# A change to a kernel

A Trainium2 kernel in Tile for eight cores. Each change is traced through the code before it is run; then its result is given, and at the end why.

## The reference

~~~python
import jax, jax.numpy as jnp
from jax import lax
import numpy as np
D_MODEL = 1024
BATCH = 1
SEQ = 512
DEPTH = 1
N_META = 16
CHUNK = 128
PAD = CHUNK - N_META
RET_HEADS = 4
RET_DK = D_MODEL // RET_HEADS
RET_DV = 2 * RET_DK
SB_HEADS = D_MODEL // 64
SB_DH = 64
D_FF = -(-8 * D_MODEL // (3 * 256)) * 256
ROPE_BASE = 10000.0
NORM_EPS = 1e-6
GN_EPS = 1e-5
PROJ_SPLIT = (
    RET_HEADS * RET_DK,
    RET_HEADS * RET_DK,
    RET_HEADS * RET_DV,
    RET_HEADS * RET_DV,
    SB_HEADS * SB_DH,
    SB_HEADS * SB_DH,
    SB_HEADS * SB_DH,
    D_MODEL,
    D_MODEL,
)
PROJ_WIDTH = sum(PROJ_SPLIT)
kernel_name = "hybrid_retention_stickbreaking_block"
def rmsnorm(x, g):
    xf = x.astype(jnp.float32)
    y = xf * lax.rsqrt(jnp.mean(xf * xf, axis=-1, keepdims=True) + NORM_EPS)
    return (y * g.astype(jnp.float32)).astype(x.dtype)
def rotary(x, pos):
    half = x.shape[-1] // 2
    inv = ROPE_BASE ** (-jnp.arange(half, dtype=jnp.float32) / half)
    ang = pos[:, None] * inv[None, :]
    cos, sin = jnp.cos(ang), jnp.sin(ang)
    x1, x2 = x[..., :half], x[..., half:]
    return jnp.concatenate([x1 * cos - x2 * sin, x1 * sin + x2 * cos], axis=-1)
def retention_chunkwise(q, k, v):
    B, H, Lp, dk = q.shape
    dv = v.shape[-1]
    n = Lp // CHUNK
    log_g = jnp.log1p(-(2.0 ** (-5.0 - jnp.arange(H, dtype=jnp.float32))))
    idx = jnp.arange(CHUNK, dtype=jnp.float32)
    diff = idx[:, None] - idx[None, :]
    decay = jnp.where(diff >= 0, jnp.exp(log_g[:, None, None] * jnp.maximum(diff, 0.0)), 0.0)
    zeta = jnp.exp(log_g[:, None] * (CHUNK - 1.0 - idx))[:, :, None]
    xi = jnp.exp(log_g[:, None] * (idx + 1.0))[:, :, None]
    g_chunk = jnp.exp(log_g * CHUNK)[:, None, None]
    qc = q.reshape(B, H, n, CHUNK, dk)
    kc = k.reshape(B, H, n, CHUNK, dk)
    vc = v.reshape(B, H, n, CHUNK, dv)
    scores = jnp.einsum('bhncd,bhnsd->bhncs', qc, kc) * decay[:, None]
    inner = jnp.einsum('bhncs,bhnse->bhnce', scores, vc)
    def step(state, inp):
        q_i, k_i, v_i = inp
        cross = jnp.einsum('bhcd,bhde->bhce', q_i, state) * xi
        state = g_chunk * state + jnp.einsum('bhsd,bhse->bhde', k_i, v_i * zeta)
        return state, cross
    s0 = jnp.zeros((B, H, dk, dv), jnp.float32)
    _, cross = lax.scan(step, s0, (qc.transpose(2, 0, 1, 3, 4), kc.transpose(2, 0, 1, 3, 4), vc.transpose(2, 0, 1, 3, 4)))
    out = inner + cross.transpose(1, 2, 0, 3, 4)
    return out.reshape(B, H, Lp, dv)
def head_groupnorm(y):
    mu = jnp.mean(y, axis=-1, keepdims=True)
    var = jnp.mean(jnp.square(y - mu), axis=-1, keepdims=True)
    return (y - mu) * lax.rsqrt(var + GN_EPS)
def stick_breaking(q, k, v):
    Lp, d = q.shape[2], q.shape[3]
    scale = d ** -0.5
    outs = []
    for i in range(Lp // CHUNK):
        lk = (i + 1) * CHUNK
        q_blk = q[:, :, i * CHUNK:lk]
        k_pre, v_pre = k[:, :, :lk], v[:, :, :lk]
        z = jnp.einsum('bhtd,bhsd->bhts', q_blk, k_pre) * scale
        t_pos = i * CHUNK + jnp.arange(CHUNK)
        s_pos = jnp.arange(lk)
        valid = (s_pos[None, :] < t_pos[:, None]) & (s_pos[None, :] >= PAD)
        log_not = jnp.where(valid, jax.nn.log_sigmoid(-z), 0.0)
        after = lax.cumsum(log_not, axis=3, reverse=True) - log_not
        a = jnp.where(valid, jnp.exp(jax.nn.log_sigmoid(z) + after), 0.0)
        outs.append(jnp.einsum('bhts,bhse->bhte', a, v_pre))
    return jnp.concatenate(outs, axis=2)
def hybrid_mixer(hn, w_in, w_ret_out, w_sb_out, w_out):
    B, L, _ = hn.shape
    dtype = hn.dtype
    proj = hn @ w_in
    rq, rk, rv, rg, sq, sk, sv, ga, gb = jnp.split(proj, list(np.cumsum(PROJ_SPLIT)[:-1]), axis=-1)
    def heads(t, h):
        t = t.reshape(B, L, h, -1).transpose(0, 2, 1, 3).astype(jnp.float32)
        return jnp.pad(t, ((0, 0), (0, 0), (PAD, 0), (0, 0)))
    def merge_heads(t):
        t = t[:, :, PAD:]
        return t.transpose(0, 2, 1, 3).reshape(B, L, -1)
    pos = jnp.arange(L + PAD, dtype=jnp.float32) - PAD
    q_r = rotary(heads(rq, RET_HEADS), pos) * (RET_DK ** -0.5)
    k_r = rotary(heads(rk, RET_HEADS), pos)
    y_ret = head_groupnorm(retention_chunkwise(q_r, k_r, heads(rv, RET_HEADS)))
    y_ret = (jax.nn.silu(rg.astype(jnp.float32)) * merge_heads(y_ret)).astype(dtype) @ w_ret_out
    y_sb = merge_heads(stick_breaking(heads(sq, SB_HEADS), heads(sk, SB_HEADS), heads(sv, SB_HEADS)))
    y_sb = y_sb.astype(dtype) @ w_sb_out
    merged = jax.nn.sigmoid(ga) * y_ret + jax.nn.sigmoid(gb) * y_sb
    return merged @ w_out
def swiglu(hn, w_ffn_in, w_ffn_out):
    a, b = jnp.split(hn @ w_ffn_in, 2, axis=-1)
    return (jax.nn.silu(a) * b) @ w_ffn_out
def setup_float32(seed: int = 0) -> dict:
    key = jax.random.key(0)
    ks = jax.random.split(key, 12)
    f32 = jnp.float32
    nrm = lambda k, shape, fan: jax.random.normal(k, shape, f32) * (fan ** -0.5)
    gain = lambda k: 1.0 + 0.02 * jax.random.normal(k, (DEPTH, D_MODEL), f32)
    return {
        "x": jax.random.normal(ks[0], (BATCH, SEQ, D_MODEL), f32),
        "meta_tokens": jax.random.normal(ks[1], (N_META, D_MODEL), f32),
        "w_in": nrm(ks[2], (DEPTH, D_MODEL, PROJ_WIDTH), D_MODEL),
        "w_ret_out": nrm(ks[3], (DEPTH, RET_HEADS * RET_DV, D_MODEL), RET_HEADS * RET_DV),
        "w_sb_out": nrm(ks[4], (DEPTH, SB_HEADS * SB_DH, D_MODEL), SB_HEADS * SB_DH),
        "w_out": nrm(ks[5], (DEPTH, D_MODEL, D_MODEL), D_MODEL),
        "w_ffn_in": nrm(ks[6], (DEPTH, D_MODEL, 2 * D_FF), D_MODEL),
        "w_ffn_out": nrm(ks[7], (DEPTH, D_FF, D_MODEL), D_FF),
        "norm_mix_pre": gain(ks[8]),
        "norm_mix_post": gain(ks[9]),
        "norm_ffn_pre": gain(ks[10]),
        "norm_ffn_post": gain(ks[11]),
    }
def reference_float32(x, meta_tokens, w_in, w_ret_out, w_sb_out, w_out, w_ffn_in, w_ffn_out,
              norm_mix_pre, norm_mix_post, norm_ffn_pre, norm_ffn_post):
    B = x.shape[0]
    meta = jnp.broadcast_to(meta_tokens.astype(x.dtype)[None], (B, N_META, x.shape[-1]))
    h = jnp.concatenate([meta, x], axis=1)
    for l in range(DEPTH):
        mix = hybrid_mixer(rmsnorm(h, norm_mix_pre[l]), w_in[l], w_ret_out[l], w_sb_out[l], w_out[l])
        h = h + rmsnorm(mix, norm_mix_post[l])
        ff = swiglu(rmsnorm(h, norm_ffn_pre[l]), w_ffn_in[l], w_ffn_out[l])
        h = h + rmsnorm(ff, norm_ffn_post[l])
    return h[:, N_META:]
_drawn_inputs = setup_float32
def setup_float32(seed=0):
    import zlib
    import numpy as np
    out = dict(_drawn_inputs(seed))
    spreads = {}
    factors = {'norm_mix_post': 3.466, 'norm_ffn_pre': 3.518, 'norm_ffn_post': 4.904}
    for name, (base, spread) in spreads.items():
        noise = np.random.default_rng([zlib.crc32(name.encode()), seed]).standard_normal(out[name].shape)
        drawn = base * np.exp(spread * noise) if base else spread * noise
        out[name] = __import__('jax').numpy.asarray(drawn.astype(out[name].dtype))
    for name, factor in factors.items():
        out[name] = (out[name] * factor).astype(out[name].dtype)
    return out
def setup_inputs():
    return {k: jnp.asarray(v).astype(jnp.bfloat16) for k, v in setup_float32(0).items()}
def reference(**inputs):
    out = reference_float32(**{k: v.astype(jnp.float32) for k, v in inputs.items()})
    return jax.tree.map(lambda v: v.astype(jnp.bfloat16), out)
~~~

## The kernel

This version passes the check below. Lines that stand in the diff are not repeated here, as marked.

~~~python
import numpy as np
import ml_dtypes
from concourse import mybir, bass
AF = mybir.ActivationFunctionType
ALU = mybir.AluOpType
BF = mybir.dt.bfloat16
F32 = mybir.dt.float32
ALL = [list(range(8))]
NEG = -1.0e30
def input_shard_spec():
    return {}
def _tables():
    bf = ml_dtypes.bfloat16
    half = 128
    inv = 10000.0 ** (-np.arange(half, dtype=np.float64) / half)
    pos = np.concatenate([np.arange(512) + 16, np.arange(16)]).astype(np.float64)
    ang = inv[:, None] * pos[None, :]
    rot = np.concatenate([np.cos(ang), np.sin(ang)], axis=1)
    decay = np.zeros((4, 128, 1024))
    s = np.arange(128)[:, None].astype(np.float64)
    t = np.arange(512)[None, :].astype(np.float64)
    for h in range(4):
        lg = np.log1p(-(2.0 ** (-5.0 - h)))
        decay[h, :, :512] = np.where(t >= s, np.exp(lg * np.maximum(t - s, 0)), 0.0) / 16.0
        decay[h, :16, 512:] = np.exp(lg * (16 + t - s[:16])) / 16.0
    i = np.arange(128)
    ident = np.eye(128)
    tri = -(i[:, None] >= i[None, :]).astype(np.float64)
    ones = -np.ones((128, 128))
    mask = np.where(i[:, None] >= i[None, :], NEG, 0.0)
    pair = (i[:, None] % 64 == i[None, :] % 64).astype(np.float64)
# ... lines 32 to 46 stand in the diff
    w_in = ins["w_in"]
    import contextlib
    with contextlib.ExitStack() as es:
# ... lines 50 to 59 stand in the diff
            return ps.tile(list(shape), dt, name="bank", tag="bank")
# ... lines 61 to 74 stand in the diff
        gpre = T([128, 8], BF, "gpre")
        nc.scalar.dma_start(out=gpre[:], in_=ins["norm_mix_pre"][0, :].rearrange("(k p) -> p k", p=128))
        def wload(name, col0, n, mult):
            t = T([128, 8, n], BF, name)
            load(out=t[:], in_=w_in[0, :, bass.ds(mult * n + col0, n)].rearrange("(k p) c -> p k c", p=128))
            return t
        w_sq = wload("w_sq", 6144, 128, pid)
        w_sk = wload("w_sk", 7168, 128, pid)
        w_sv = wload("w_sv", 8192, 128, pid)
        w_rk = wload("w_rk", 1024, 256, head)
        w_rq = wload("w_rq", 0, 256, head)
        rot = T([128, 2, 528], BF, "rot")
        load(out=rot[:], in_=rot_d[:, :].rearrange("p (a t) -> p a t", a=2))
        w_rv = wload("w_rv", 2048, 256, pid)
        dec = T([128, 2, 512], BF, "dec")
        load(out=dec[:], in_=decay_d[bass.ds(head, 1), :, :].rearrange("o p (a t) -> p (o a) t", a=2))
# ... lines 91 to 104 stand in the diff
        for h in range(2):
            load(out=xo[64 * h:64 * h + 64, :], in_=x[0, bass.ds(pid * 64, 64), 512 * h:512 * h + 512])
            load(out=gmp[64 * h:64 * h + 64, :], in_=ins["norm_mix_post"][0:1, 512 * h:512 * h + 512].to_broadcast([64, 512]))
# ... lines 108 to 149 stand in the diff
                nc.tensor.matmul(b[:], lhsT=w[:, k, lo:lo + 128], rhs=hnT[:, k, 0:512], start=k == 0, stop=k == 7)
            m = None
            if with_meta:
                m = P((128, 16))
# ... lines 154 to 185 stand in the diff
            return 16 if j == 0 else 128
# ... lines 187 to 198 stand in the diff
        def zmm(group, tiles, final):
            todo = [(t, e) for t, i in zip(tiles, group) for e in banks[i]]
            todo.sort(key=lambda te: te[1][2])
            for t, (h, j, lo) in todo:
                n = 512 - q0(j)
                k0 = 128 * (j - 1)
                nc.tensor.matmul(t[:, lo:lo + n], lhsT=skT[64 * h:64 * h + 64, k0:k0 + 128], rhs=sqT[64 * h:64 * h + 64, q0(j):512], start=lo == 0, stop=False)
            for t, (h, j, lo) in todo:
                nc.tensor.matmul(t[:, lo:lo + 128], lhsT=ident, rhs=mask, start=False, stop=final and (lo > 0 or j != 2))
        def soft(group):
            tiles = [P() for _ in group]
            zmm(group, tiles, True)
            for t, i in zip(tiles, group):
                nc.scalar.activation(sp[:, i, 0:wide[i]], t[:, 0:wide[i]], AF.Softplus)
        def zmeta(stop):
            t = P()
            nc.tensor.matmul(t[:64, :], lhsT=skm[:], rhs=sqT[:], start=True, stop=stop)
            return t
        soft((0, 1))
        soft((2, 3))
# ... lines 219 to 230 stand in the diff
        for h in range(2):
            for dst, j, src in ((r3, 3, None), (r2, 2, r3), (r1, 1, r2)):
                a0, a1 = q0(j), q0(j) + 128
                nc.gpsimd.tensor_copy(dst[:, h, a0:a1], view(sp, h, j, a0, a1))
                other = view(sp, h, 4, 384, 512) if src is None else src[:, h, a1:512]
                nc.vector.tensor_tensor(dst[:, h, a1:512], view(sp, h, j, a1, 512), other, op=ALU.add)
        def attn(group):
            tiles = [P() for _ in group]
            zmm(group, tiles, False)
            for t, i in zip(tiles, group):
                for h, j, lo in banks[i]:
                    n = 512 - q0(j)
                    nc.tensor.matmul(t[:, lo:lo + n], lhsT=tri, rhs=sp[:, i, lo:lo + n], start=False, stop=j == 4)
                    if j < 4:
                        src, t0 = {1: (r2, 128), 2: (r3, 256), 3: (None, 384)}[j]
                        rhs = view(sp, h, 4, 384, 512) if src is None else src[:, h, t0:512]
                        nc.tensor.matmul(t[:, lo + t0 - q0(j):lo + n], lhsT=nones, rhs=rhs, start=False, stop=j != 2)
                nc.scalar.activation(aT[:, i, 0:wide[i]], t[:, 0:wide[i]], AF.Exp)
        def attn_meta():
            t = zmeta(False)
            nc.tensor.matmul(t[:64, :], lhsT=trim, rhs=sp[:64, 6, :], start=False, stop=False)
            for h in range(2):
                nc.tensor.matmul(t[:64, :], lhsT=nonem[h], rhs=r1[:, h, :], start=False, stop=h == 1)
            nc.scalar.activation(aT[:64, 6, :], t[:64, :], AF.Exp)
        kraw = T([128, 2, 528], BF, "kraw")
        qraw = T([128, 2, 512], BF, "qraw")
        def rkp(i):
            b, m = projT(w_rk, 128 * i, True)
            nc.scalar.activation(kraw[:, i, 0:512], b[:], AF.Copy)
            nc.vector.tensor_copy(kraw[:, i, 512:528], m[:])
        def rqp(i):
            b, _ = projT(w_rq, 128 * i)
            nc.scalar.activation(qraw[:, i, :], b[:], AF.Copy)
        def rotate(raw, n, name):
            tcos = T([128, 2, n], BF, name + "c")
            tsin = T([128, 2, n], BF, name + "s")
            o = T([128, 2, n], BF, name)
            nc.vector.tensor_tensor(tcos[:], raw[:], rot[:, 0:1, 0:n].to_broadcast([128, 2, n]), op=ALU.mult)
            nc.vector.tensor_tensor(tsin[:], raw[:], rot[:, 1:2, 0:n].to_broadcast([128, 2, n]), op=ALU.mult)
            nc.vector.tensor_tensor(o[:, 0, :], tcos[:, 0, :], tsin[:, 1, :], op=ALU.subtract)
            nc.vector.tensor_tensor(o[:, 1, :], tcos[:, 1, :], tsin[:, 0, :], op=ALU.add)
            return o
        rkp(0)
        rkp(1)
        attn((0, 1))
        kr = rotate(kraw, 528, "kr")
        rqp(0)
        attn((2, 3))
        rqp(1)
# ... lines 280 to 293 stand in the diff
            for h in range(2):
                nc.tensor.matmul(yb[64 * h:64 * h + 64, q0(j):512], lhsT=sv[:, j, 64 * h:64 * h + 64],
# ... lines 296 to 308 stand in the diff
            bank = P()
            for j in (jj for jj in (0, 1, 2, 4, 3) if slot[jj][0] == bk):
                lo, n, r = slot[j][1], 512 - q0(j), nrow(j)
                k0 = 512 if j == 0 else 128 * (j - 1)
                for i in range(2):
                    nc.tensor.matmul(bank[:r, lo:lo + n], lhsT=kr[:, i, k0:k0 + r], rhs=qr[:, i, q0(j):512], start=i == 0, stop=i == 1)
# ... lines 315 to 391 stand in the diff
            rs = T([128, 1], F32, "rs" + tag)
            nc.scalar.activation(junk[:, :512], src, AF.Square, accum_out=ss[:])
            b = P((128, 1))
            nc.tensor.matmul(b[:], lhsT=pairm[:], rhs=ss[:], start=True, stop=True)
            nc.vector.tensor_scalar(ms[:], b[:], 1.0 / 1024, eps, op0=ALU.mult, op1=ALU.add)
            nc.gpsimd.tensor_tensor(rs[:], ms[:], nhalf[:, 0:1], op=ALU.pow)
            return rs
        def post(src, g, resid, out, tag):
            tmp = T([128, 512], F32, "tmp" + tag)
            rs = pair_rstd(src, 4e-6, tag)
            nc.vector.scalar_tensor_tensor(tmp[:], src, rs[:, 0:1], g, op0=ALU.mult, op1=ALU.mult)
            nc.vector.tensor_tensor(out, tmp[:], resid, op=ALU.add)
# ... lines 404 to 410 stand in the diff
        hn2 = T([128, 512], BF, "hn2")
        nc.vector.tensor_scalar(hn2[:], h1[:], rs2[:, 0:1], None, op0=ALU.mult)
        pt = P((128, 4, 128), BF)
        for j in range(4):
            nc.tensor.transpose(pt[:, j, :], hn2[:, 128 * j:128 * j + 128], ident)
        h2T = T([128, 2, 4, 64], BF, "h2T")
        nc.vector.tensor_tensor(h2T[:].rearrange("p h j t -> p j h t"), pt[:].rearrange("p j (h t) -> p j h t", h=2),
                                gffn[:].rearrange("p (h j) -> p j h", h=2).unsqueeze(3).to_broadcast([128, 4, 2, 64]), op=ALU.mult)
        h2all = T([128, 8, 8, 64], BF, "h2all")
        with tc.collective(replica_groups=ALL, shared_outs=[h2all[:]], sems=1) as cc:
# ... lines 421 to 426 stand in the diff
        tha = T([128, 3, 512], BF, "tha")
        sa = T([128, 3, 512], BF, "sa")
        nc.gpsimd.memset(act[96:128, 2, :], 0.0)
        for b3 in range(3):
            n = 128 if b3 < 2 else 96
            ba = P()
            bb = P()
            for w, b in ((w_fa, ba), (w_fb, bb)):
                for k in range(8):
                    nc.tensor.matmul(b[:n, :], lhsT=w[:, k, 128 * b3:128 * b3 + n], rhs=h2all[:, :, k, :], start=k == 0, stop=k == 7)
            nc.scalar.activation(tha[:n, b3, :], ba[:n, :], AF.Tanh, scale=0.5)
            nc.vector.scalar_tensor_tensor(sa[:n, b3, :], tha[:n, b3, :], 1.0, ba[:n, :], op0=ALU.add, op1=ALU.mult)
            nc.vector.tensor_tensor(act[:n, b3, :], sa[:n, b3, :], bb[:n, :], op=ALU.mult)
        aall = T([128, 8, 3, 64], BF, "aall")
        with tc.collective(replica_groups=ALL, shared_outs=[aall[:]], sems=1) as cc:
            i = cc.remote_dma_broadcast_einops(aall[:], act[:].rearrange("p b (s f) -> p b s f", s=8), remote_sem=cc.sems[0], rearrange="R p b S f -> S p R b f")
            cc.wait_inc(cc.sems[0], i, acquire=[aall[:]])
        bf_ = P()
        for b3 in range(3):
            n = 128 if b3 < 2 else 96
            for r in range(8):
                for h in range(2):
                    nc.tensor.matmul(bf_[64 * h:64 * h + 64, :], lhsT=aall[:n, r, b3, :], rhs=w_fo[b3][:n, r, 512 * h:512 * h + 512],
                                     start=r == 0 and b3 == 0, stop=r == 7 and b3 == 2)
        res = T([128, 512], BF, "res")
        post(bf_[:], gfp[:], h1[:], res[:], "p3")
        rall = T([128, 8, 512], BF, "rall")
        with tc.collective(replica_groups=ALL, shared_outs=[rall[:]], sems=1) as cc:
            i = cc.remote_dma_broadcast_einops(rall[:], res[:], remote_sem=cc.sems[0], repeat="R p f -> S p R f")
            cc.wait_inc(cc.sems[0], i, acquire=[rall[:]])
        ov = outs[0][0].rearrange("(r t) (h c) -> h t r c", t=64, h=2)
        for h in range(2):
            (nc.sync if h == 0 else nc.scalar).dma_start(out=ov[h], in_=rall[64 * h:64 * h + 64, :, :])
~~~

## The check

Each version is built for the chip and then run in the instruction-level simulator with its race detector on. The run must end, and the outputs must be finite and agree with the reference within bounds. A version can fail by a data race, a semaphore race, a deadlock, NaN or inf, wrong values, a read of memory that it has not written, or a refusal by the build. The simulator fills memory that was never written with NaN and refuses most reads of bytes that still belong to an earlier tile. Tile gives a tile its slot at its first write; tiles of one tag take their slots in the order in which the code first writes them, while other ready work may be reordered; a deadlock over slots is found when the kernel is built. The race detector takes semaphore waits and drains, with what follows from them, as order. Queue order serves between TensorE's matmuls and transposes, except in the row-tile case below; on another engine it does not order a compute instruction's write after an earlier compute instruction's read, whatever the distance. It also counts as data races, when nothing orders them, two engines on one PSUM bank and 32-partition quadrant, reads included; two matmuls from different row tiles of one tiling mode into one bank and quadrant; and two Pool instructions in which different Q7 cores both read or both write the same 16 partitions, the cores being counted from each operand's start partition. A wait on an engine's compute instruction covers its earlier compute instructions. Most reads of SBUF or PSUM bytes last written under another tensor's name are refused, padding included.

## Change 1, to the kernel above

~~~diff
--- before.py
+++ after.py
@@ -32,15 +32,14 @@
     seg = lambda n: np.concatenate([np.full((n, 16), v) for v in (1, 0, 2, 0)], axis=1)
     trim = np.zeros((128, 64))
     trim[0:16, 0:16] = trim[32:48, 32:48] = tri[:16, :16]
-    mats = np.concatenate([ident, tri, ones, mask, trim, -1.0 * (seg(128) == 1), -1.0 * (seg(128) == 2), np.zeros((128, 64))], axis=1)
-    return rot.astype(bf), decay.astype(bf), mats.astype(bf), pair.astype(np.float32)
+    mats = np.concatenate([ident, tri, ones, mask, trim, -1.0 * (seg(128) == 1), -1.0 * (seg(128) == 2), np.zeros((128, 64)), pair], axis=1)
+    return rot.astype(bf), decay.astype(bf), mats.astype(bf)
 def kernel(tc, ins, outs):
     nc = tc.nc
-    rot_np, decay_np, mats_np, pair_np = _tables()
+    rot_np, decay_np, mats_np = _tables()
     rot_d = nc.inline_tensor(rot_np, name="rot_tab")
     decay_d = nc.inline_tensor(decay_np, name="decay_tab")
     mats_d = nc.inline_tensor(mats_np, name="mats_tab")
-    pair_d = nc.inline_tensor(pair_np, name="pair_tab")
     pid = nc.sync.partition_id()
     head = pid // 2
     x, meta = ins["x"], ins["meta_tokens"]
@@ -50,10 +49,10 @@
         es.enter_context(tc.manual_schedule(engines={mybir.EngineType.PE}))
         pool = es.enter_context(tc.sbuf_pool(name="sb", bufs=1))
         ps = es.enter_context(tc.psum_pool(name="ps", bufs=8))
-        tags = {"tg": "kraw", "h1": "qraw", "xs": "t0", "ysall": "t0", "sp": "t1", "rall": "t1", "aT": "t2", "h2all": "t2", "yrall": "t3", "w_fo2": "t3",
+        tags = {"rn": "w_sq", "th": "w_sq", "u": "w_sk", "sgx": "w_sk", "sgo": "w_sv", "gown": "xm", "gall": "rsb", "ysnd": "rot", "traw": "dec", "tg": "dec", "tall": "junk2", "aall": "w_rv", "w_fo1": "w_ro", "ms_": "sqT", "mg": "skT", "uT": "graw", "xs": "t0", "h2all": "t0", "w_fo2": "w_so", "hnT": "t3", "rall": "t3",
                 "w_rk": "t4", "w_fa": "t4", "w_rq": "t5", "w_fb": "t5", "r1": "t6", "tha": "t6", "r2": "t7", "sa": "t7",
-                "r3": "t8", "act": "t8", "th": "t9", "rn": "t9", "tmpp1": "ta", "tmpp3": "ta", "krc": "tb", "qrc": "tb",
-                "krs": "tc", "qrs": "tc", "xn0": "td", "xn1": "te", "xn2": "td", "xn3": "te", "xnm": "td"}
+                "r3": "t8", "act": "t8", "tmpp1": "ta", "tmpp3": "ta", "krc": "tb", "qrc": "tb",
+                "krs": "tc", "qrs": "tc", "kraw": "td", "h1": "td", "qraw": "te", "yall": "te"}
         def T(shape, dt, name):
             return pool.tile(shape, dt, name=name, tag=tags.get(name, name))
         def P(shape=(128, 512), dt=F32):
@@ -61,14 +60,16 @@
         load = nc.sync.dma_start
         def after(ld, other):
             tc.add_manual_dep(ld.ins, other.ins.name, mybir.DependencyInfo(mybir.DependencyClass.Sync, mybir.DependencyReason.DATA), reason="load after exchange")
-        mats = T([128, 6, 128], BF, "mats")
+        mats = T([128, 7, 128], BF, "mats")
         xs = T([128, 4, 1024], BF, "xs")
         load(out=xs[:, 0, :], in_=x[0, 0:128, :])
-        nc.scalar.dma_start(out=mats[:], in_=mats_d[:, :].rearrange("p (a b) -> p a b", a=6))
+        nc.scalar.dma_start(out=mats[:], in_=mats_d[:, :].rearrange("p (a b) -> p a b", a=7))
         for c in range(1, 4):
             load(out=xs[:, c, :], in_=x[0, 128 * c:128 * (c + 1), :])
-        xm = T([16, 1024], BF, "xm")
-        load(out=xm[:], in_=meta[:, :])
+        xm = T([48, 1024], BF, "xm")
+        nc.gpsimd.memset(xm[:], 0.0)
+        nc.scalar.dma_start(out=xm[0:16, :], in_=meta[:, :])
+        nc.scalar.dma_start(out=xm[32:48, :], in_=meta[:, :])
         ident, tri, nones, mask = (mats[:, i, :] for i in range(4))
         trim = mats[:64, 4, 0:64]
         nonem = (mats[:, 4, 64:128], mats[:, 5, 0:64])
@@ -91,14 +92,6 @@
         w_rg = wload("w_rg", 4096, 256, pid)
         w_ga = wload("w_ga", 9216, 128, pid)
         w_gb = wload("w_gb", 10240, 128, pid)
-        w_so = T([128, 8, 128], BF, "w_so")
-        load(out=w_so[:], in_=ins["w_sb_out"][0, :, bass.ds(pid * 128, 128)].rearrange("(k p) c -> p k c", p=128))
-        w_ro = T([128, 16, 128], BF, "w_ro")
-        load(out=w_ro[:], in_=ins["w_ret_out"][0, :, bass.ds(pid * 128, 128)].rearrange("(k p) c -> p k c", p=128))
-        w_o = T([128, 8, 1024], BF, "w_o")
-        load(out=w_o[:], in_=ins["w_out"][0, :, :].rearrange("(k p) c -> p k c", p=128))
-        pairm = T([128, 128], F32, "pairm")
-        load(out=pairm[:], in_=pair_d[:, :])
         xo = T([128, 512], BF, "xo")
         gmp = T([128, 512], BF, "gmp")
         gfp = T([128, 512], BF, "gfp")
@@ -108,42 +101,54 @@
             load(out=gfp[64 * h:64 * h + 64, :], in_=ins["norm_ffn_post"][0:1, 512 * h:512 * h + 512].to_broadcast([64, 512]))
         gffn = T([128, 8], BF, "gffn")
         load(out=gffn[:], in_=ins["norm_ffn_pre"][0, :].rearrange("(k p) -> p k", p=128))
-        nhalf = T([128, 4], F32, "nhalf")
+        w_so = T([128, 8, 1024], BF, "w_so")
+        load(out=w_so[:], in_=ins["w_sb_out"][0].rearrange("(k p) c -> p k c", p=128))
+        w_ro = T([128, 16, 1024], BF, "w_ro")
+        for a in range(2):
+            load(out=w_ro[:, 8 * a:8 * a + 8, :], in_=ins["w_ret_out"][0, 1024 * a:1024 * a + 1024, :].rearrange("(k p) c -> p k c", p=128))
+        w_o = T([128, 8, 1024], BF, "w_o")
+        load(out=w_o[:], in_=ins["w_out"][0, :, :].rearrange("(k p) c -> p k c", p=128))
+        nhalf = T([128, 8], F32, "nhalf")
         nc.gpsimd.memset(nhalf[:], -0.5)
         hnT = T([128, 8, 560], BF, "hnT")
-        nc.gpsimd.memset(hnT[:, :, 528:544], 0.0)
         junk = T([128, 1024], BF, "junk")
         junk2 = T([128, 1024], BF, "junk2")
         gpf = T([128, 8], F32, "gpf")
         nc.vector.tensor_copy(gpf[:], gpre[:])
+        ssq = T([128, 5], F32, "ssq")
+        nc.gpsimd.memset(ssq[:], 1.0)
+        identf = T([128, 128], F32, "identf")
+        pairm = T([128, 128], F32, "pairm")
         pts = [P((128, 2, 512), BF) for _ in range(4)]
-        ptm = P((128, 8, 16), BF)
-        def prenorm(src, p, tag, eng, dst):
-            ss = T([128, 1], F32, "ss" + tag)
-            rs = T([128, 1], F32, "rs" + tag)
-            ms = T([128, 1], F32, "ms" + tag)
-            xn = T([128, 1024], BF, "xn" + tag)
+        ptm = P((128, 8, 48), BF)
+        def square(eng, src, p, c):
             if eng == "a":
-                nc.scalar.activation(junk[:p], src, AF.Square, accum_out=ss[:p])
+                nc.scalar.activation(junk[:p], src, AF.Square, accum_out=ssq[:p, c:c + 1])
             else:
-                nc.vector.scalar_tensor_tensor(junk2[:p], src, 1.0, src, op0=ALU.mult, op1=ALU.mult, accum_out=ss[:p])
-            nc.vector.tensor_scalar(ms[:p], ss[:p], 1.0 / 1024, 1e-6, op0=ALU.mult, op1=ALU.add)
-            nc.gpsimd.tensor_tensor(rs[:p], ms[:p], nhalf[:p, 0:1], op=ALU.pow)
-            nc.vector.tensor_scalar(xn[:p], src, rs[:p, 0:1], None, op0=ALU.mult)
+                nc.vector.scalar_tensor_tensor(junk2[:p], src, 1.0, src, op0=ALU.mult, op1=ALU.mult, accum_out=ssq[:p, c:c + 1])
+        for c in range(4):
             for k in range(8):
-                nc.tensor.transpose(dst(k), xn[:p, 128 * k:128 * k + 128], ident[:p, :p])
-        prenorm(xs[:, 0, :], 128, "0", "a", lambda k: pts[k // 2][:, k % 2, 0:128])
-        prenorm(xs[:, 1, :], 128, "1", "d", lambda k: pts[k // 2][:, k % 2, 128:256])
-        prenorm(xs[:, 2, :], 128, "2", "a", lambda k: pts[k // 2][:, k % 2, 256:384])
-        prenorm(xm[:], 16, "m", "a", lambda k: ptm[:, k, :])
-        prenorm(xs[:, 3, :], 128, "3", "d", lambda k: pts[k // 2][:, k % 2, 384:512])
-        for o in (512, 544):
-            nc.vector.tensor_tensor(hnT[:, :, o:o + 16], ptm[:], gpre[:].unsqueeze(2).to_broadcast([128, 8, 16]), op=ALU.mult)
+                nc.tensor.transpose(pts[k // 2][:, k % 2, 128 * c:128 * c + 128], xs[:, c, 128 * k:128 * k + 128], ident)
         for k in range(8):
-            if k % 2:
+            nc.tensor.transpose(ptm[:, k, :], xm[:, 128 * k:128 * k + 128], ident[:48, :48])
+        square("a", xs[:, 0, :], 128, 0)
+        square("d", xs[:, 1, :], 128, 1)
+        square("a", xs[:, 2, :], 128, 2)
+        for k in range(8):
+            if k % 2 == 0:
                 nc.scalar.activation(hnT[:, k, 0:512], pts[k // 2][:, k % 2, :], AF.Copy, scale=gpf[:, k:k + 1])
             else:
                 nc.vector.tensor_scalar(hnT[:, k, 0:512], pts[k // 2][:, k % 2, :], gpf[:, k:k + 1], None, op0=ALU.mult)
+        square("d", xs[:, 3, :], 128, 3)
+        square("a", xm[:], 48, 4)
+        nc.vector.tensor_tensor(hnT[:, :, 512:560], ptm[:], gpre[:].unsqueeze(2).to_broadcast([128, 8, 48]), op=ALU.mult)
+        nc.gpsimd.tensor_copy(identf[:], ident)
+        nc.gpsimd.tensor_copy(pairm[:], mats[:, 6, :])
+        ms5 = T([128, 5], F32, "ms5")
+        rs5 = T([128, 5], F32, "rs5")
+        rsq = T([128, 5], F32, "rsq")
+        nc.vector.tensor_scalar(ms5[:], ssq[:], 1.0 / 1024, 1e-6, op0=ALU.mult, op1=ALU.add)
+        nc.gpsimd.tensor_tensor(rs5[:], ms5[:], nhalf[:, 0:5], op=ALU.pow)
         def projT(w, lo, with_meta=False):
             b = P()
             for k in range(8):
@@ -154,32 +159,63 @@
                 for k in range(8):
                     nc.tensor.matmul(m[:], lhsT=w[:, k, lo:lo + 128], rhs=hnT[:, k, 512:528], start=k == 0, stop=k == 7)
             return b, m
-        def tokproj(w, n, dst):
+        def vproj(w, n, mm):
             per = 512 // n
+            out = []
             for g in range(4 // per):
                 b = P((128, per, n))
                 for i in range(per):
                     c = g * per + i
                     for k in range(8):
                         nc.tensor.matmul(b[:, i, :], lhsT=hnT[:, k, 128 * c:128 * c + 128], rhs=w[:, k, :], start=k == 0, stop=k == 7)
-                dst(g * per, per, b)
-        def vproj(w, n, v, eng, mm, meta_out):
-            def ev(c0, per, b):
-                if eng == "a":
-                    nc.scalar.activation(v[:, 1 + c0:1 + c0 + per, :], b[:], AF.Copy)
-                else:
-                    nc.vector.tensor_copy(v[:, 1 + c0:1 + c0 + per, :], b[:])
-            tokproj(w, n, ev)
+                out.append(b)
             m = P((mm, n))
             for k in range(8):
                 nc.tensor.matmul(m[:], lhsT=hnT[:, k, 512:512 + mm], rhs=w[:, k, :], start=k == 0, stop=k == 7)
-            meta_out(m)
+            return out, m
+        def pairproj(wa, wb):
+            out = []
+            for g in range(2):
+                b = P((128, 4, 128))
+                for i in range(4):
+                    t0 = 64 * (4 * g + i)
+                    for k in range(8):
+                        for a, w in ((0, wa), (1, wb)):
+                            nc.tensor.matmul(b[64 * a:64 * a + 64, i, :], lhsT=hnT[:, k, t0:t0 + 64], rhs=w(k), start=k == 0, stop=k == 7)
+                out.append(b)
+            return out
+        def exchange(dst, src):
+            with tc.collective(replica_groups=ALL, shared_outs=[dst[:]], sems=1) as cc:
+                i = cc.remote_dma_broadcast_einops(dst[:], src[:], remote_sem=cc.sems[0], rearrange="R p S f -> S p R f")
+                cc.wait_inc(cc.sems[0], i, acquire=[dst[:]])
+                return cc.last_trigger
+        bq, _ = projT(w_sq, 0)
+        rsb = T([128, 512], F32, "rsb")
+        br = P()
+        bk, m = projT(w_sk, 0, True)
+        for c in range(4):
+            nc.tensor.matmul(br[:, 128 * c:128 * c + 128], lhsT=rs5[:, c:c + 1].to_broadcast([128, 128]), rhs=identf[:], start=True, stop=True)
+        brm = P((128, 16))
+        nc.tensor.matmul(brm[:], lhsT=rs5[:16, 4:5].to_broadcast([16, 128]), rhs=identf[:16, :16], start=True, stop=True)
+        nc.scalar.activation(rsb[:], br[:], AF.Copy)
+        rsbm = T([128, 16], F32, "rsbm")
+        nc.scalar.activation(rsbm[:], brm[:], AF.Copy)
+        nc.vector.tensor_tensor(rsq[:], rs5[:], rs5[:], op=ALU.mult)
         sqT = T([128, 512], BF, "sqT")
-        b, _ = projT(w_sq, 0)
-        nc.scalar.activation(sqT[:], b[:], AF.Copy, scale=0.125)
+        nc.vector.scalar_tensor_tensor(sqT[:], bq[:], 0.125, rsb[:], op0=ALU.mult, op1=ALU.mult)
         skT = T([128, 512], BF, "skT")
-        b, m = projT(w_sk, 0, True)
-        nc.scalar.activation(skT[:, 0:512], b[:], AF.Copy)
+        nc.vector.tensor_tensor(skT[:], bk[:], rsb[:], op=ALU.mult)
+        skm = T([128, 64], BF, "skm")
+        nc.gpsimd.memset(skm[:], 0.0)
+        for h in range(2):
+            nc.vector.tensor_tensor(skm[64 * h:64 * h + 64, 32 * h:32 * h + 16], m[64 * h:64 * h + 64, :], rsbm[64 * h:64 * h + 64, :], op=ALU.mult)
+        sv = T([128, 5, 128], BF, "sv")
+        nc.gpsimd.memset(sv[:, 0, :], 0.0)
+        (bv,), m = vproj(w_sv, 128, 48)
+        for c in range(4):
+            nc.vector.tensor_scalar(sv[:, 1 + c, :], bv[:, c, :], rs5[:, c:c + 1], None, op0=ALU.mult)
+        for h in range(2):
+            nc.vector.tensor_scalar(sv[32 * h:32 * h + 16, 0, 64 * h:64 * h + 64], m[32 * h:32 * h + 16, 64 * h:64 * h + 64], rs5[32 * h:32 * h + 16, 4:5], None, op0=ALU.mult)
         def q0(j):
             return max(j - 1, 0) * 128
         def nrow(j):
@@ -187,12 +223,8 @@
         banks = [[(0, 1, 0)], [(1, 1, 0)], [(0, 2, 0), (0, 4, 384)], [(1, 2, 0), (1, 4, 384)], [(0, 3, 0)], [(1, 3, 0)]]
         where = {(h, j): (i, lo) for i, bk in enumerate(banks) for h, j, lo in bk}
         wide = [512, 512, 512, 512, 256, 256]
-        sp = T([128, 7, 512], BF, "sp")
-        aT = T([128, 7, 512], BF, "aT")
-        skm = T([128, 64], BF, "skm")
-        nc.gpsimd.memset(skm[:], 0.0)
-        for h in range(2):
-            nc.vector.tensor_copy(skm[64 * h:64 * h + 64, 32 * h:32 * h + 16], m[64 * h:64 * h + 64, :])
+        spaT = T([128, 14, 512], BF, "spaT")
+        sp, aT = spaT[:, 0:7, :], spaT[:, 7:14, :]
         def view(t, h, j, lo, hi):
             i, c = where[h, j]
             return t[:, i, c + lo - q0(j):c + hi - q0(j)]
@@ -219,12 +251,6 @@
         soft((4, 5))
         t = zmeta(True)
         nc.scalar.activation(sp[:64, 6, :], t[:64, :], AF.Softplus)
-        sv = T([128, 5, 128], BF, "sv")
-        nc.gpsimd.memset(sv[:, 0, :], 0.0)
-        def sv_meta(m):
-            for h in range(2):
-                nc.vector.tensor_copy(sv[32 * h:32 * h + 16, 0, 64 * h:64 * h + 64], m[32 * h:32 * h + 16, 64 * h:64 * h + 64])
-        vproj(w_sv, 128, sv, "d", 48, sv_meta)
         r3 = T([128, 2, 512], BF, "r3")
         r2 = T([128, 2, 512], BF, "r2")
         r1 = T([128, 2, 512], BF, "r1")
@@ -280,14 +306,25 @@
         attn((4, 5))
         attn_meta()
         qr = rotate(qraw, 512, "qr")
+        sso = T([128, 1], F32, "sso")
+        mso = T([128, 1], F32, "mso")
+        rso = T([128, 1], F32, "rso")
+        r2o = T([128, 1], F32, "r2o")
+        rho = T([128, 1], F32, "rho")
+        c4o = T([128, 1], F32, "c4o")
+        nc.vector.scalar_tensor_tensor(junk2[:, 0:512], xo[:], 1.0, xo[:], op0=ALU.mult, op1=ALU.mult, accum_out=sso[:])
+        bo = P((128, 1))
+        nc.tensor.matmul(bo[:], lhsT=pairm[:], rhs=sso[:], start=True, stop=True)
+        nc.vector.tensor_scalar(mso[:], bo[:], 1.0 / 1024, 1e-6, op0=ALU.mult, op1=ALU.add)
+        nc.gpsimd.tensor_tensor(rso[:], mso[:], nhalf[:, 0:1], op=ALU.pow)
+        nc.vector.tensor_tensor(r2o[:], rso[:], rso[:], op=ALU.mult)
+        nc.vector.tensor_scalar(rho[:], rso[:], 0.5, None, op0=ALU.mult)
+        nc.vector.tensor_scalar(c4o[:], r2o[:], 4.0, None, op0=ALU.mult)
         rv = T([128, 5, 256], BF, "rv")
-        vproj(w_rv, 256, rv, "d", 16, lambda m: nc.vector.tensor_copy(rv[:16, 0, :], m[:]))
-        w_fa = T([128, 8, 352], BF, "w_fa")
-        load(out=w_fa[:], in_=ins["w_ffn_in"][0, :, bass.ds(pid * 352, 352)].rearrange("(k p) c -> p k c", p=128))
-        w_fb = T([128, 8, 352], BF, "w_fb")
-        load(out=w_fb[:], in_=ins["w_ffn_in"][0, :, bass.ds(pid * 352 + 2816, 352)].rearrange("(k p) c -> p k c", p=128))
-        w_fo = []
-        wf = ins["w_ffn_out"][0].rearrange("(r q) c -> q r c", q=352)
+        bvs, m = vproj(w_rv, 256, 16)
+        for g in range(2):
+            nc.vector.tensor_copy(rv[:, 1 + 2 * g:3 + 2 * g, :], bvs[g][:])
+        nc.vector.tensor_copy(rv[:16, 0, :], m[:])
         yb = P()
         nc.tensor.matmul(yb[:], lhsT=sv[:64, 0, :], rhs=aT[:64, 6, :], start=True, stop=False)
         for j in (1, 2, 3, 4):
@@ -296,13 +333,13 @@
                                  rhs=view(aT, h, j, q0(j), 512), start=False, stop=j == 4)
         ysT = T([128, 512], BF, "ysT")
         nc.vector.tensor_copy(ysT[:], yb[:])
-        ysall = T([128, 8, 512], BF, "ysall")
-        with tc.collective(replica_groups=ALL, shared_outs=[ysall[:]], sems=1) as cc:
-            i = cc.remote_dma_broadcast_einops(ysall[:], ysT[:], remote_sem=cc.sems[0], repeat="R p f -> S p R f")
-            cc.wait_inc(cc.sems[0], i, acquire=[ysall[:]])
-            ys_sent = cc.last_trigger
-        w_fo.append(T([128, 8, 1024], BF, "w_fo0"))
-        after(load(out=w_fo[0][:], in_=wf[0:128]), ys_sent)
+        ysall = T([128, 8, 64], BF, "ysall")
+        exchange(ysall, ysT[:].rearrange("p (s f) -> p s f", s=8))
+        graw = T([128, 8, 128], BF, "graw")
+        for g, b in enumerate(pairproj(lambda k: w_rg[:, k, 0:128], lambda k: w_rg[:, k, 128:256])):
+            nc.scalar.activation(graw[:, 4 * g:4 * g + 4, :], b[:], AF.Copy)
+        gall = T([128, 8, 128], BF, "gall")
+        exchange(gall, graw)
         slot = {0: (0, 0), 1: (1, 0), 2: (2, 0), 4: (2, 384), 3: (3, 0)}
         sc = T([128, 4, 512], BF, "sc")
         for bk in range(4):
@@ -315,77 +352,97 @@
             for j in (jj for jj in (0, 1, 2, 4, 3) if slot[jj][0] == bk):
                 lo, n, r = slot[j][1], 512 - q0(j), nrow(j)
                 d = dec[:16, 1, :] if j == 0 else dec[:, 0, 0:n]
-                nc.vector.tensor_tensor(sc[:r, bk, lo:lo + n], bank[:r, lo:lo + n], d, op=ALU.mult)
-        th = T([128, 4, 256], BF, "th")
-        sg = T([128, 4, 256], BF, "sg")
-        def gate_out(c0, per, b):
-            nc.scalar.activation(th[:, c0:c0 + per, :], b[:], AF.Tanh, scale=0.5)
-            nc.vector.scalar_tensor_tensor(sg[:, c0:c0 + per, :], th[:, c0:c0 + per, :], 1.0, b[:], op0=ALU.add, op1=ALU.mult)
-        tokproj(w_rg, 256, gate_out)
-        ro = []
-        stats = T([128, 4, 6], F32, "stats")
+                nc.vector.scalar_tensor_tensor(sc[:r, bk, lo:lo + n], bank[:r, lo:lo + n], rsq[:r, (j + 4) % 5:(j + 4) % 5 + 1], d, op0=ALU.mult, op1=ALU.mult)
+        ysnd = T([128, 8, 66], F32, "ysnd")
+        ysv = ysnd[:].rearrange("p s f -> p (s f)").bitcast(BF).rearrange("p (s f) -> p s f", s=8)
         for g in range(2):
-            bank = P((128, 2, 256))
-            for ii in range(2):
-                i = 2 * g + ii + 1
-                for j in range(i + 1):
+            bank = P((128, 4, 128))
+            for ii in range(4):
+                b8 = 4 * g + ii
+                last = b8 // 2 + 1
+                for j in range(last + 1):
                     r = nrow(j)
-                    lo = slot[j][1] + 128 * (i - 1) - q0(j)
-                    nc.tensor.matmul(bank[:, ii, :], lhsT=sc[:r, slot[j][0], lo:lo + 128], rhs=rv[:r, j, :], start=j == 0, stop=j == i)
-                nc.vector.bn_stats(stats[:, i - 1, :], bank[:, ii, :])
-            ro.append(bank)
-        stall = T([128, 8, 4, 6], F32, "stall")
-        with tc.collective(replica_groups=ALL, shared_outs=[stall[:]], sems=1) as cc:
-            i = cc.remote_dma_broadcast_einops(stall[:], stats[:], remote_sem=cc.sems[0], repeat="R p a f -> S p R a f")
-            cc.wait_inc(cc.sems[0], i, acquire=[stall[:]])
-        tg = T([128, 2, 512], BF, "tg")
-        for i, w in enumerate((w_ga, w_gb)):
-            b, _ = projT(w, 0)
-            nc.scalar.activation(tg[:, i, :], b[:], AF.Tanh, scale=0.5)
-        vpid = nc.vector.partition_id()
-        mine = T([128, 4, 2, 6], F32, "mine")
-        nc.vector.tensor_copy(mine[:], stall[:, bass.ds(vpid // 2 * 2, 2), :, :].rearrange("p r a f -> p a r f"))
+                    lo = slot[j][1] + 64 * b8 - q0(j)
+                    for e in range(2):
+                        nc.tensor.matmul(bank[64 * e:64 * e + 64, ii, :], lhsT=sc[:r, slot[j][0], lo:lo + 64], rhs=rv[:r, j, 128 * e:128 * e + 128], start=j == 0, stop=j == last)
+                st = ysnd[:, b8, 64:66]
+                nc.vector.tensor_scalar(ysv[:, b8, 0:128], bank[:, ii, :], 1.0, 0.0, op0=ALU.mult, op1=ALU.add, accum_out=st[:, 0:1])
+                nc.scalar.activation(junk[:, 0:128], bank[:, ii, :], AF.Square, accum_out=st[:, 1:2])
+        yall = T([128, 8, 66], F32, "yall")
+        yav = yall[:].rearrange("p s f -> p (s f)").bitcast(BF).rearrange("p (s f) -> p s f", s=8)
+        y_sent = exchange(yall, ysnd)
+        w_fa = T([128, 8, 352], BF, "w_fa")
+        after(load(out=w_fa[:], in_=ins["w_ffn_in"][0, :, bass.ds(pid * 352, 352)].rearrange("(k p) c -> p k c", p=128)), y_sent)
+        w_fb = T([128, 8, 352], BF, "w_fb")
+        after(load(out=w_fb[:], in_=ins["w_ffn_in"][0, :, bass.ds(pid * 352 + 2816, 352)].rearrange("(k p) c -> p k c", p=128)), y_sent)
+        w_fo = []
+        wf = ins["w_ffn_out"][0].rearrange("(r q) c -> q r c", q=352)
+        th = T([128, 8, 128], BF, "th")
+        sgx = T([128, 8, 128], BF, "sgx")
+        sgo = T([128, 8, 128], BF, "sgo")
+        nc.scalar.activation(th[:], gall[:], AF.Tanh, scale=rho[:, 0:1])
+        nc.vector.tensor_scalar(sgx[:], gall[:], r2o[:, 0:1], None, op0=ALU.mult)
+        nc.vector.scalar_tensor_tensor(sgo[:], th[:], 1.0, sgx[:], op0=ALU.add, op1=ALU.mult)
+        traw = T([128, 8, 128], BF, "traw")
+        for g, b in enumerate(pairproj(lambda k: w_ga[:, k, :], lambda k: w_gb[:, k, :])):
+            nc.scalar.activation(traw[:, 4 * g:4 * g + 4, :], b[:], AF.Copy)
+        tall = T([128, 8, 128], BF, "tall")
+        t_sent = exchange(tall, traw)
+        gown = T([128, 2, 4, 128], BF, "gown")
+        nc.scalar.dma_start(out=gown[64:128, 0], in_=tall[0:64, 4:8, :])
+        nc.scalar.dma_start(out=gown[0:64, 1], in_=tall[64:128, 0:4, :])
+        nc.gpsimd.tensor_copy(gown[0:64, 0], tall[0:64, 0:4, :])
+        nc.gpsimd.tensor_copy(gown[64:128, 1], tall[64:128, 4:8, :])
+        w_fo.append(T([128, 8, 1024], BF, "w_fo0"))
+        after(load(out=w_fo[0][:], in_=wf[0:128]), t_sent)
+        bst = P((128, 4, 2))
+        stv = yall[:, :, 64:66]
+        for q in range(2):
+            nc.tensor.matmul(bst[:], lhsT=pairm[:], rhs=stv.rearrange("p (h q) f -> p q h f", q=2)[:, q], start=q == 0, stop=q == 1)
         mv = T([128, 4, 2], F32, "mv")
-        for i in range(4):
-            nc.vector.bn_aggr(mv[:, i, :], mine[:, i, :, :].rearrange("p r f -> p (r f)"))
+        m2 = T([128, 4], F32, "m2")
+        var = T([128, 4], F32, "var")
         v4 = T([128, 4], F32, "v4")
         rs4 = T([128, 4], F32, "rs4")
-        nc.vector.tensor_scalar(v4[:], mv[:, :, 1], 4.0, 4e-5, op0=ALU.mult, op1=ALU.add)
-        nc.gpsimd.tensor_tensor(rs4[:], v4[:], nhalf[:], op=ALU.pow)
-        rn = T([128, 4, 256], BF, "rn")
-        u = T([128, 4, 256], BF, "u")
-        pt = P((128, 2, 512), BF)
-        for i in range(4):
-            nc.vector.tensor_scalar(rn[:, i, :], ro[i // 2][:, i % 2, :], mv[:, i, 0:1], rs4[:, i:i + 1], op0=ALU.subtract, op1=ALU.mult)
-            nc.vector.tensor_tensor(u[:, i, :], rn[:, i, :], sg[:, i, :], op=ALU.mult)
-            for b2 in range(2):
-                nc.tensor.transpose(pt[:, b2, 128 * i:128 * i + 128], u[:, i, 128 * b2:128 * b2 + 128], ident)
-        yrT = T([128, 2, 512], BF, "yrT")
-        nc.scalar.activation(yrT[:, 0, :], pt[:, 0, :], AF.Copy)
-        nc.vector.tensor_copy(yrT[:, 1, :], pt[:, 1, :])
-        yrall = T([128, 8, 2, 512], BF, "yrall")
-        with tc.collective(replica_groups=ALL, shared_outs=[yrall[:]], sems=1) as cc:
-            i = cc.remote_dma_broadcast_einops(yrall[:], yrT[:], remote_sem=cc.sems[0], repeat="R p b f -> S p R b f")
-            cc.wait_inc(cc.sems[0], i, acquire=[yrall[:]])
-            yr_sent = cc.last_trigger
-        w_fo.append(T([128, 8, 1024], BF, "w_fo1"))
-        after(load(out=w_fo[1][:], in_=wf[128:256]), yr_sent)
+        nc.vector.tensor_scalar(mv[:], bst[:], 1.0 / 512, None, op0=ALU.mult)
+        nc.vector.tensor_tensor(m2[:], mv[:, :, 0], mv[:, :, 0], op=ALU.mult)
+        nc.vector.tensor_tensor(var[:], mv[:, :, 1], m2[:], op=ALU.subtract)
+        nc.vector.tensor_scalar(var[:], var[:], 0.0, None, op0=ALU.max)
+        nc.vector.tensor_scalar(v4[:], var[:], c4o[:, 0:1], 4e-5, op0=ALU.mult, op1=ALU.add)
+        nc.gpsimd.tensor_tensor(rs4[:], v4[:], nhalf[:, 0:4], op=ALU.pow)
         bs = P()
         for r in range(8):
-            nc.tensor.matmul(bs[:], lhsT=w_so[:, r, :], rhs=ysall[:, r, :], start=r == 0, stop=r == 7)
+            for h in range(2):
+                nc.tensor.matmul(bs[64 * h:64 * h + 64, :], lhsT=ysall[:, r, :], rhs=w_so[:, r, 512 * h:512 * h + 512], start=r == 0, stop=r == 7)
+        rn = T([128, 8, 128], BF, "rn")
+        u = T([128, 8, 128], BF, "u")
+        pt = P((128, 8, 128), BF)
+        uT = T([128, 8, 128], BF, "uT")
+        for h in range(4):
+            nc.vector.tensor_scalar(rn[:, 2 * h:2 * h + 2, :], yav[:, 2 * h:2 * h + 2, 0:128], mv[:, h, 0:1], rs4[:, h:h + 1], op0=ALU.subtract, op1=ALU.mult)
+            nc.vector.tensor_tensor(u[:, 2 * h:2 * h + 2, :], rn[:, 2 * h:2 * h + 2, :], sgo[:, 2 * h:2 * h + 2, :], op=ALU.mult)
+            for r in (2 * h, 2 * h + 1):
+                nc.tensor.transpose(pt[:, r, :], u[:, r, :], ident)
+            if h == 1:
+                nc.scalar.activation(uT[:, 0:4, :], pt[:, 0:4, :], AF.Copy)
+        nc.vector.tensor_copy(uT[:, 4:8, :], pt[:, 4:8, :])
+        tg = T([128, 2, 512], BF, "tg")
+        nc.scalar.activation(tg[:], gown[:].rearrange("p a r f -> p a (r f)"), AF.Tanh, scale=rho[:, 0:1])
         ms_ = T([128, 512], BF, "ms_")
         nc.vector.scalar_tensor_tensor(ms_[:], tg[:, 1, :], 1.0, bs[:], op0=ALU.add, op1=ALU.mult)
         br = P()
         for k in range(16):
-            nc.tensor.matmul(br[:], lhsT=w_ro[:, k, :], rhs=yrall[:, k // 2, k % 2, :], start=k == 0, stop=k == 15)
+            for h in range(2):
+                nc.tensor.matmul(br[64 * h:64 * h + 64, :], lhsT=uT[:, k // 2, 64 * (k % 2):64 * (k % 2) + 64], rhs=w_ro[:, k, 512 * h:512 * h + 512], start=k == 0, stop=k == 15)
         mr_ = T([128, 512], BF, "mr_")
-        mT = T([128, 512], BF, "mT")
+        mg = T([128, 512], BF, "mg")
         nc.vector.scalar_tensor_tensor(mr_[:], tg[:, 0, :], 1.0, br[:], op0=ALU.add, op1=ALU.mult)
-        nc.vector.tensor_tensor(mT[:], mr_[:], ms_[:], op=ALU.add)
-        mall = T([128, 8, 64], BF, "mall")
-        with tc.collective(replica_groups=ALL, shared_outs=[mall[:]], sems=1) as cc:
-            i = cc.remote_dma_broadcast_einops(mall[:], mT[:].rearrange("p (s f) -> p s f", s=8), remote_sem=cc.sems[0], rearrange="R p S f -> S p R f")
-            cc.wait_inc(cc.sems[0], i, acquire=[mall[:]])
+        nc.vector.tensor_tensor(mg[:], mr_[:], ms_[:], op=ALU.add)
+        pt = P((128, 4, 128), BF)
+        for j in range(4):
+            nc.tensor.transpose(pt[:, j, :], mg[:, 128 * j:128 * j + 128], ident)
+        mT = T([128, 4, 128], BF, "mT")
+        nc.vector.tensor_copy(mT[:], pt[:])
         def pair_rstd(src, eps, tag):
             ss = T([128, 1], F32, "ss" + tag)
             ms = T([128, 1], F32, "mm" + tag)
@@ -404,7 +461,7 @@
         bm = P()
         for r in range(8):
             for h in range(2):
-                nc.tensor.matmul(bm[64 * h:64 * h + 64, :], lhsT=mall[:, r, :], rhs=w_o[:, r, 512 * h:512 * h + 512], start=r == 0, stop=r == 7)
+                nc.tensor.matmul(bm[64 * h:64 * h + 64, :], lhsT=mT[:, r % 4, 64 * (r // 4):64 * (r // 4) + 64], rhs=w_o[:, r, 512 * h:512 * h + 512], start=r == 0, stop=r == 7)
         h1 = T([128, 512], F32, "h1")
         post(bm[:], gmp[:], xo[:], h1[:], "p1")
         rs2 = pair_rstd(h1[:], 1e-6, "p2")
@@ -421,6 +478,8 @@
             i = cc.remote_dma_broadcast_einops(h2all[:], h2T[:].rearrange("p h j t -> p (h j) t"), remote_sem=cc.sems[0], repeat="R p k f -> S p R k f")
             cc.wait_inc(cc.sems[0], i, acquire=[h2all[:]])
             h2_sent = cc.last_trigger
+        w_fo.append(T([128, 8, 1024], BF, "w_fo1"))
+        after(load(out=w_fo[1][:], in_=wf[128:256]), h2_sent)
         w_fo.append(T([128, 8, 1024], BF, "w_fo2"))
         after(load(out=w_fo[2][:96], in_=wf[256:352]), h2_sent)
         act = T([128, 3, 512], BF, "act")
~~~

### Trace

1. Hunks in order.
- Tables: `pair` moves into `mats` as bf16 block 6.
- Tags: many new sharings (`gown` on `xm`, `gall` on `rsb`, `ysnd` on `rot`, `tall` on `junk2`, `yall` on `te`, `w_fo1` on `w_ro`, `w_fo2` on `w_so`).
- Prologue: `xm` grows to 48 rows, raw x is transposed, `ssq`/`rs5` carry row norms.
- Projections: `vproj` returns banks; `pairproj` and `exchange` are new; `rsb`, `rsbm` broadcast the norms.
- `sp` and `aT` become halves of `spaT`; own-token norms `rso`, `r2o`, `rho`, `c4o` appear.
- Exchanges `ysall`, `gall`, `yall`, `tall` go all-to-all; `sc` gains `rsq`; `gown` is assembled by two DMAs and two Pool copies.
- Output projections become token-major; `w_fo1` loads after `h2_sent`.

2. Are all bytes of `xm` and `hnT` written? The memset covers 48 rows, then DMAs fill 0:16 and 32:48. `ptm` is 8·48·2 = 768 B, each output starting at a multiple of 96 B with even length, so the paired 2-byte transpose writes stay aligned. `hnT[:, :, 512:560]` takes all 48, with zeros at 528:544, so the dropped memset is replaced.

3. Norms. `ssq` is preset to 1.0, then columns 0..3 get 128 rows and column 4 gets 48. Rows 16..31 of column 4 sum to 0, giving a finite 1000 that no later line uses. `br`: for c=0, out[m,n] = Σ rs5[k,0]·I[k,n] = rs5[n,0]; c=3 lands at 384:512. Each `start=True` clears bits, not data, and nothing accumulates across c. Stationary and moving are both F32.

4. PSUM slots. First writes run `pts` (4), `ptm`, `bq`, `bk`, `m`: eight banks. Then `br` is ninth and needs `pts[0]`, released by the `hnT` copies that `bq` already needed. `br = P()` precedes `bk` in the text, but its first write follows, which matches write order. `brm` takes the next freed bank. No cycle forms.

5. `pairproj` interleaves two groups in one bank: a=0 on partitions 0:64, a=1 on 64:128. Do the starts erase each other? The Trainium skill's PSUM page limits the zero region to the bank times the quadrants written; quadrants 0-1 and 2-3 are disjoint. K is 128 for both, so these are column tiles. At i=1 the start clears bits of finished i=0 columns only. The same holds for `bank` in the `ysnd` loop, `bs`, `br` and `bm`.

6. Retention scaling. k and v lack their norms; `(j + 4) % 5` gives 4 for j=0, 0 for j=1, 3 for j=4, matching the meta column and chunks. q's factor is restored by `v4 = var·4r² + 4e-5` with `r2o` in `sgx`: (y−m)·rs4·r²·gall·(1+th) equals r·(y−m)/√(r²var+eps) times silu(r·g). Consistent.

7. `ysnd`: 8·66 F32, viewed as 132 bf16 per s; 0:128 hold values, and F32 slots 64 and 65 hold sums. For b8=0, last=1, columns 0:64 of j=0,1; b8=3, last=2, lo for j=2 is 0+192−128=64; b8=7, last=4, lo for j=4 is 384+448−384=448. All within 512 and every byte is written before the exchange. DVE and ACT both read `bank[:, ii, :]`; the framework serialises same-bank accesses by two engines.

8. `bst`: q=0 takes r=0,2,4,6 and q=1 takes 1,3,5,7; `pairm` sums the two partition halves, so 4·128 = 512 values per head, matching `1.0 / 512`. `uT[:, k//2, 64*(k%2):...]` holds channels 256r+128a, equal to block k of `w_ro`. `gown[64:128, 0]` takes ga columns 512..1023 and `gown[0:64, 1]` takes gb columns 0..511; all four quarters are written.

9. Slot sharing. `th` is read by `sgo` before `rn` is written on `w_sq`; `sgx` before `u`; `traw` before `tg`; `graw` before `uT`. `w_fo1` waits on the `br` matmuls, `w_fo2` on `bs`. `junk2`'s last write is the `xo` square, earlier than `tall`. First-write order agrees in each. The exchanged targets are `shared_outs`, whose readiness the collective manages; its internals are not printed.

10. Space in bytes, rounding small tiles to 32: prologue tiles and weights through `pairm` reach 128736; `ms5`..`sv` bring 134400; `spaT` 148736; t6-t8 157952; tb-te 166400; `kr`, `qr` and own statistics 170752; `rv`, `ysT`, `ysall`, `graw`, `sc` 181504; `w_fo0` 197888; the tail 205504. The limit is about 208 KiB, leaving about 7,300. It fits.

11. Pool neighbours. `nc.gpsimd.tensor_copy(gown[64:128, 1], tall[64:128, 4:8, :])` starts at 64, so core 0 serves 64..79. The `rs4` pow starts at 0, so core 4 serves 64..79. Is there an order? `rs4` waits on `v4`, from `bst` and `yall`; the copy waits on `tall`. Neither chain contains the other. The bytes differ: `gown`/`tall` against `rs4`/`v4`/`nhalf`. If the rule counts partitions alone, this pair can be a race; if it needs shared bytes, it is clean.

12. The kernel already holds `nc.gpsimd.memset(act[96:128, 2, :], 0.0)`, where cores 0-1 write partitions that cores 6-7 write in the pows. That memset depends on `r3`'s slot, with no printed data edge to `rs2`. This is weak evidence that disjoint bytes are tolerated, since a hidden collective wait could also order it.

13. Quadrants and operands. `skm`'s multiply has one PSUM input and one SBUF input at 64h. `sv`'s scalar `rs5[32:48, 4:5]` starts in the same quadrant as its PSUM input. `sgo`, `u` and `m2` start at 0. The matmuls of `bst` and `bo` are F32 on both sides. DVE and ACT alternate on one `pts` bank in the `hnT` loop, serialised like step 7.

14. Weighing. Arithmetic, slots, space and banks close. The riskiest new access is the Pool copy at partition 64 beside the `rs4` pow. The forecast is a pass, with a Pool core race as the main alternative.

Verdict before the run: it passes the check (chance of passing: 62 in 100).

### Result

The version passed the check.

## Why change 1 passed

A near version produced NaN or inf:

~~~text
concourse.bass_interp.WorkerFailure: Worker process crashed during simulation: 3 (exit code 1), 5 (exit code 1), 6 (exit code 1), 7 (exit code 1), 8 (exit code 1)
Worker 3 raised bass_rust.NonfiniteError: ysnd_739 has 2 nan elements, 0.011837121212121212%
(The other workers' errors are in this exception's `raised`, and on stderr.)
~~~

From that version to this one:

~~~diff
--- before.py
+++ after.py
@@ -354,5 +354,6 @@
                 d = dec[:16, 1, :] if j == 0 else dec[:, 0, 0:n]
                 nc.vector.scalar_tensor_tensor(sc[:r, bk, lo:lo + n], bank[:r, lo:lo + n], rsq[:r, (j + 4) % 5:(j + 4) % 5 + 1], d, op0=ALU.mult, op1=ALU.mult)
-        ysnd = T([128, 8, 132], BF, "ysnd")
+        ysnd = T([128, 8, 66], F32, "ysnd")
+        ysv = ysnd[:].rearrange("p s f -> p (s f)").bitcast(BF).rearrange("p (s f) -> p s f", s=8)
         for g in range(2):
             bank = P((128, 4, 128))
@@ -365,8 +366,9 @@
                     for e in range(2):
                         nc.tensor.matmul(bank[64 * e:64 * e + 64, ii, :], lhsT=sc[:r, slot[j][0], lo:lo + 64], rhs=rv[:r, j, 128 * e:128 * e + 128], start=j == 0, stop=j == last)
-                st = ysnd[:, b8, 128:132].bitcast(F32)
-                nc.vector.tensor_scalar(ysnd[:, b8, 0:128], bank[:, ii, :], 1.0, 0.0, op0=ALU.mult, op1=ALU.add, accum_out=st[:, 0:1])
+                st = ysnd[:, b8, 64:66]
+                nc.vector.tensor_scalar(ysv[:, b8, 0:128], bank[:, ii, :], 1.0, 0.0, op0=ALU.mult, op1=ALU.add, accum_out=st[:, 0:1])
                 nc.scalar.activation(junk[:, 0:128], bank[:, ii, :], AF.Square, accum_out=st[:, 1:2])
-        yall = T([128, 8, 132], BF, "yall")
+        yall = T([128, 8, 66], F32, "yall")
+        yav = yall[:].rearrange("p s f -> p (s f)").bitcast(BF).rearrange("p (s f) -> p s f", s=8)
         y_sent = exchange(yall, ysnd)
         w_fa = T([128, 8, 352], BF, "w_fa")
@@ -395,5 +397,5 @@
         after(load(out=w_fo[0][:], in_=wf[0:128]), t_sent)
         bst = P((128, 4, 2))
-        stv = yall[:, :, 128:132].bitcast(F32)
+        stv = yall[:, :, 64:66]
         for q in range(2):
             nc.tensor.matmul(bst[:], lhsT=pairm[:], rhs=stv.rearrange("p (h q) f -> p q h f", q=2)[:, q], start=q == 0, stop=q == 1)
@@ -418,5 +420,5 @@
         uT = T([128, 8, 128], BF, "uT")
         for h in range(4):
-            nc.vector.tensor_scalar(rn[:, 2 * h:2 * h + 2, :], yall[:, 2 * h:2 * h + 2, 0:128], mv[:, h, 0:1], rs4[:, h:h + 1], op0=ALU.subtract, op1=ALU.mult)
+            nc.vector.tensor_scalar(rn[:, 2 * h:2 * h + 2, :], yav[:, 2 * h:2 * h + 2, 0:128], mv[:, h, 0:1], rs4[:, h:h + 1], op0=ALU.subtract, op1=ALU.mult)
             nc.vector.tensor_tensor(u[:, 2 * h:2 * h + 2, :], rn[:, 2 * h:2 * h + 2, :], sgo[:, 2 * h:2 * h + 2, :], op=ALU.mult)
             for r in (2 * h, 2 * h + 1):
~~~

The place most likely to break is the mixed payload of the third all-to-all. `ysnd` carries bf16 values and two fp32 sums per slot. In the near version the tile was `T([128, 8, 132], BF, "ysnd")`, and the sums were written through `ysnd[:, b8, 128:132].bitcast(F32)`. Each fp32 sum then sits in the tile as two bf16 elements. The low half holds mantissa bits, and read as bf16 these can have an all-ones exponent, which is NaN although the sum is finite.

The run reported "ysnd_739 has 2 nan elements, 0.011837121212121212%". Two out of 128·132 = 16896 elements give that percentage, so the count likely covers one b8 slot of 132 bf16 elements over 128 partitions: the finiteness check reads at bf16. The rule, that the check goes by the dtype of the tile or access, comes from the message, not a skill page.

The version here declares `ysnd = T([128, 8, 66], F32, "ysnd")`, writes sums through `st = ysnd[:, b8, 64:66]` as native fp32, and uses the bf16 view `ysv`, which spans the whole tile, only at 0:128, where the values lie. Pairs of ordinary finite bf16 values read as fp32 stay finite, because the upper value supplies the exponent. `yall`, `stv` and `yav` follow the same layout on the receiving side.

On a chip. No chip run of this version is shown, and a pass in the simulator leaves that open.

The trace in hindsight. The forecast was right. Step 7 traced the deciding buffer and found its values at 0:128 and F32 sums at 64:66, but asked only whether bytes were written, not how a dtype-based finite check would read them. Step 14 instead named the Pool copy beside the `rs4` pow as riskiest; the pass settles that doubt for the detector only. Step 12's analogy rested on a guess. Step 5's "K is 128 for both" is false for `bank` in the `ysnd` loop, which it includes: there K is `r = nrow(j)`, 16 at j=0, still from partition 0. Step 10's totals recount exactly, since every marked gap stands in the diff. Step 3's "no later line uses" is too strong: the `rsq` multiply squares that 1000, though `rsq[:r, ...]` with r = 16 at j=0 never reads those rows of column 4.

To carry over. When a tile packs fp32 sums beside bf16 values, check which dtype each access reads it at: an fp32 word read as two bf16 elements can show NaN, while two ordinary finite bf16 values read as fp32 stay finite.
